# A change to a kernel

A Trainium2 kernel in raw Bass. Each change is traced through the code before it is run; then its result is given, and at the end why.

## The inputs

From the reference program:

~~~python
D_MODEL = 1024
BATCH = 1
SEQ = 512
DEPTH = 2
PLE_DIM = 256
RET_HEADS = 4
RET_DK = 128
RET_DV = 128
RET_CHUNK = 128
POOL_WINDOWS = (2, 4, 8, 16)
POOL_GROUP = 128
POOL_WIDTH = len(POOL_WINDOWS) * POOL_GROUP
AB_IN = RET_HEADS * (2 * RET_DK + 2 * RET_DV) + POOL_WIDTH
AB_MIX = RET_HEADS * RET_DV + POOL_WIDTH
C_HEADS = 16
C_HEAD_DIM = 64
C_Q_RANK = 256
C_KV_RANK = 256
IDX_HEADS = 8
IDX_DIM = 64
IDX_TOPK_MAX = 256
Q_BLOCK = 128
C_IN = C_Q_RANK + C_KV_RANK + IDX_HEADS * IDX_DIM + IDX_DIM + IDX_HEADS
N_GROUPS = 4
EXPERTS_PER_GROUP = 8
N_EXPERTS = N_GROUPS * EXPERTS_PER_GROUP
TOPK_IN_GROUP = 2
EXPERT_FF = 512
MOE_BLOCK = 128
ALPHA = (2.0 * DEPTH) ** 0.25
BETA = (8.0 * DEPTH) ** -0.25
LN_EPS = 1e-5
N_EVEN = (DEPTH + 1) // 2
N_ODD = DEPTH // 2
kernel_name = "hybrid_retention_pool_dsa_hmoe"
~~~

The reference program's inputs, by name, type and shape:

~~~text
x: float32 [1, 512, 1024]
p: float32 [2, 1, 512, 256]
ab_w_in: float32 [1, 1024, 2560]
ret_gn_g: float32 [1, 512]
pool_w: float32 [1, 4, 128, 128]
pool_scale: float32 [1, 512]
ab_w_out: float32 [1, 1024, 1024]
c_w_in: float32 [1, 1024, 1096]
c_q_norm: float32 [1, 256]
c_kv_norm: float32 [1, 256]
c_w_uq: float32 [1, 256, 1024]
c_w_uk: float32 [1, 256, 16, 64]
c_w_uv: float32 [1, 256, 16, 64]
c_w_out: float32 [1, 1024, 1024]
ln1_g: float32 [2, 1024]
ln1_b: float32 [2, 1024]
ln2_g: float32 [2, 1024]
ln2_b: float32 [2, 1024]
moe_w_group: float32 [2, 1024, 4]
moe_b_group: float32 [2, 4]
moe_w_expert: float32 [2, 1024, 32]
moe_b_expert: float32 [2, 32]
moe_w_gu: float32 [2, 32, 1024, 1024]
moe_w_down: float32 [2, 32, 512, 1024]
ple_w_gate: float32 [2, 1024, 1024]
ple_w_proj: float32 [2, 256, 1024]
~~~

## The kernel

This version passes the check below. Parts that the changes do not touch are left out, as marked.

~~~python
from contextlib import ExitStack
import concourse.bass as bass
from concourse import mybir
F32 = mybir.dt.float32
F32R = mybir.dt.float32r
BF16 = mybir.dt.bfloat16
U32 = mybir.dt.uint32
I32 = mybir.dt.int32
ALU = mybir.AluOpType
ACT = mybir.ActivationFunctionType
AX = mybir.AxisListType
P = 128
SEQ = 512
D = 1024
T = SEQ // P
KD = D // P
NB = 512
PLE = 256
# ... lines 19 to 21 left out
AH, HD = 16, 64
RANK = 256
IH = 8
TOPK = min(256, SEQ // 4)
NG, EPG = 4, 8
NE = NG * EPG
FF = 512
SLOTS = 64
# ... lines 30 to 32 left out
ALPHA = 4.0 ** 0.25
# ... lines 34 to 37 left out
def build(nc, A, out):
    ctx = ExitStack()
    ctx.enter_context(nc.allow_non_contiguous_dma(reason="small vectors to one feature per partition"))
    with ctx:
        def sb(name, shape, dt=F32):
            return ctx.enter_context(nc.sbuf_tensor(name, shape, dt))
        def lasting(name):
            return ctx.enter_context(nc.semaphore(name))
# ... lines 46 to 53 left out
            def end():
                for s in Stages.cleared:
                    nc.release_semaphore(s)
                for s in Stages.now:
                    nc.gpsimd.sem_clear(s)
                Stages.now, Stages.cleared = [], Stages.now
        sem = Stages.new
        def dram(name, shape):
            return nc.dram_tensor(name, shape, F32, kind="Internal").ap()
        def three(ap, b):
            return ap.rearrange("p (a b) -> p a b", b=b)
        X = sb("X", [P, T, D])
        w1 = sb("w1", [P, 4096])
        w2 = sb("w2", [P, 4096])
        w3 = sb("w3", [P, 4096])
        w4 = sb("w4", [P, 4096])
        ln_g = sb("ln_g", [P, D])
        ln_b = sb("ln_b", [P, D])
        ident = sb("ident", [P, P])
# ... lines 73 to 84 left out
        PS = ctx.enter_context(nc.psum_tensor("PS", [P, 8, NB], F32))
        x_rows = dram("x_rows", [SEQ, D])
        y_rows = dram("y_rows", [2 * SEQ * 2, NB])
        table = dram("table", [NE * TABLE, 4])
        class Jobs:
            def __init__(self, name, owners):
                self.owners = owners
                self.full = sem(f"{name}_full")
                self.emptied = {o: sem(f"{name}_by_{o}") for o in sorted(set(owners))}
# ... lines 94 to 100 left out
        class Own:
            def __init__(self, eng, name):
                self.eng, self.sem, self.n = eng, sem(name), 0
            def done(self, ins):
                self.n += 1
                ins.then_inc(self.sem, 1)
                self.eng.wait_ge(self.sem, self.n)
            def mark(self, ins):
                self.n += 1
                ins.then_inc(self.sem, 1)
            def wait(self):
                self.eng.wait_ge(self.sem, self.n)
        class Turn:
            def __init__(self, name, bank):
                self.full, self.copied = sem(f"{name}_full"), sem(f"{name}_copied")
                self.bank = bank
            def pe(self, pe, t):
                for k in range(KD):
                    m = pe.transpose(PS[:, self.bank(t) + k // 4, (k % 4) * P:(k % 4 + 1) * P],
                                     X[:, t, k * P:(k + 1) * P], ident[:, :])
                m.then_inc(self.full, 1)
            def act(self, act, t):
                act.wait_ge(self.full, t + 1)
                for u in range(2):
                    act.activation(XT[:, 4 * u:4 * u + 4, t * P:(t + 1) * P], three(PS[:, self.bank(t) + u, :], P),
                                   ACT.Copy).then_inc(self.copied, 1)
            def wait(self, eng, t):
                eng.wait_ge(self.copied, 2 * (t + 1))
        def fetch_sqrt(act):
            act.activation(unread[:, :], eps[:, 0:1], ACT.Sqrt)
# ... lines 131 to 133 left out
            def __init__(self, name):
                self.var, self.std, self.done = sem(f"{name}_var"), sem(f"{name}_std"), sem(f"{name}_done")
                self.name = name
            def dve_stats(self, dve, own, t, c):
                own.mark(dve.bn_stats(stats[:, 2 * t + c, :], X[:, t, c * NB:(c + 1) * NB]))
# ... lines 139 to 148 left out
            def act_tile(self, act, t):
                act.wait_ge(self.var, t + 1)
                act.activation(rstd[:, 8 + t:9 + t], mv[:, t, 1:2], ACT.Sqrt, bias=eps[:, 0:1])\
                   .then_inc(self.std, 1)
# ... lines 153 to 155 left out
        def rows(w, n):
            return w.rearrange("(k p) n -> p k n", p=P)
# ... lines 158 to 164 left out
        s_ln = lasting("s_ln")
# ... lines 166 to 175 left out
        PIECES = [(0, k, k + 2) for k in range(0, KD, 2)] + [(n, k, k + 4) for n in range(1, 5) for k in (0, 4)]
# ... lines 177 to 184 left out
        with ExitStack() as first:
            def early(name, shape, dt=F32):
                return first.enter_context(nc.sbuf_tensor(name, shape, dt))
# ... lines 188 to 211 left out
                def _(pool):
                    pool.memset(ones[:, :], 1.0).then_inc(s_bf, 1)
                    pool.wait_ge(s_const, 80)
                    pool.tensor_copy(tri[:, :], tri32).then_inc(s_bf, 1)
                    pool.wait_ge(s_bf, 2)
# ... lines 217 to 327 left out
        XT = sb("XT", [P, KD, SEQ])
        w_out0 = [three(slim[1][:, :], NB), three(wide[0][:, 0:4096], NB)]
        pair = [(wide[1], slim[0]), (wide[0], slim[1])]
# ... lines 331 to 333 left out
        def load_gu(eng, l, q, e, halves=(0, 1)):
# ... lines 335 to 362 left out
        LAST = [("map", 0), ("map", 1), ("turn", 0), ("map", 2), ("turn", 1), ("map", 3), ("turn", 2), ("turn", 3)]
        mt = Jobs("mixed", ["act"] * len(LAST))
        with nc.Block() as block:
            @block.sync
            def _(sp):
                sp.dma_start(PW, A["pool_w"][0].rearrange("g c d -> c g d")).then_inc(s_pool, 16)
                sp.dma_start(w_out0[0], rows(A["ab_w_out"][0, :, 0:NB], NB)).then_inc(s_wout[0], 16)
                sp.dma_start(w_out0[1], rows(A["ab_w_out"][0, :, NB:D], NB)).then_inc(s_wout[1], 16)
                load_gu(sp, 0, 0, 0)
                load_dn(sp, 0, 0, 0)
# ... lines 373 to 407 left out
            def _(dve):
# ... lines 409 to 437 left out
            def _(act):
# ... lines 439 to 450 left out
        def route_views():
            at, views = [0], {}
            def take(name, *shape, rows=P, dt=F32):
# ... lines 454 to 481 left out
            take("M", T, NE, dt=BF16)
            take("bias", NG + NE)
            take("rows", 2 * NE, dt=U32)
# ... lines 485 to 490 stand in the diff
                take(name, NE * 7, rows=1)
            take("top", 16, rows=1)
            take("start_i", 16, rows=1, dt=I32)
# ... lines 494 to 498 left out
        R = route_views()
        LG_ALL = PS[:, 0:2 * T:2, 0:NG + NE]
        def out_projection(l, mixed, w_halves, w_sems, load_first, then_load):
            n = f"out{l}"
            sums = Jobs(f"{n}_sum", ["dve"] * 8)
            norm = Norm(f"{n}_norm")
            turn = Turn(f"{n}_turn", lambda t: 2 * t)
            s_rows = sem(f"{n}_rows")
            s_wr, s_more, s_empty = sem(f"{n}_router_w"), sem(f"{n}_more"), sem(f"{n}_empty")
            with nc.Block() as block:
                @block.tensor
                def _(pe):
# ... lines 511 to 535 left out
                def _(dve):
                    own = Own(dve, f"{n}_own")
                    dve.wait_ge(s_ln, 64 * l + 32)
                    for t in range(T):
                        for c in range(2):
                            sums.wait_full(dve, 2 * t + c)
                            xs = X[:, t, c * NB:(c + 1) * NB]
# ... lines 543 to 548 left out
                def _(act):
                    fetch_sqrt(act)
                    for t in range(T + 1):
                        if t >= 1:
                            turn.act(act, t - 1)
                        if t < T:
                            norm.act_tile(act, t)
                @block.sync
                def _(sp):
# ... lines 558 to 566 left out
                    sp.dma_start(R["empty"], A["c_empty"]).then_inc(s_empty, 16)
                    sp.wait_ge(s_empty, 16)
                    sp.dma_start(table.rearrange("(p s) c -> p (s c)", p=P), R["empty"]).then_inc(s_empty, 16)
                    for t in range(T):
                        sp.wait_ge(norm.done, t + 1)
                        sp.dma_start(x_rows[t * P:(t + 1) * P, :], X[:, t, :]).then_inc(s_rows, 16)
# ... lines 573 to 578 left out
            Stages.end()
        RK = three(PS[:, 1, 0:T * NE], NE)
# ... lines 581 to 588 stand in the diff
        def over_columns(ap, n):
            return ap.rearrange("p (t o) -> p t o", o=1).broadcast_to([P, ap.shape[1], n])
        def route(l):
# ... lines 592 to 595 left out
            s_zero = sem(f"{n}_zero")
            with nc.Block() as block:
                @block.sync
                def _(sp):
                    load_third_dn(sp, l)
                @block.tensor
                def _(pe):
# ... lines 603 to 616 left out
                def _(act):
# ... lines 618 to 622 left out
                    act.wait_ge(s_diff, 1)
                    act.activation(R["ex"], R["diff"], ACT.Exp).then_inc(s_ex, 1)
# ... lines 625 to 631 stand in the diff
                    G8, es, ef, gf, OH = R["G8"], R["es"], R["ef"], R["gf"], R["OH"]
                    entry = R["entry"]
                    own.mark(dve.memset(G8, -BIG))
                    own.mark(dve.memset(entry, 0.0))
                    own.wait()
# ... lines 637 to 643 left out
                    own.wait()
                    dve.tensor_scalar(R["ngmax"], R["gtop"][:, :, 0], -1.0, None, ALU.mult).then_inc(s_gmax, 1)
                    for t in range(T):
                        own.mark(dve.max_index(R["gidx"][:, t, :], R["gtop"][:, t, :], G8[:, t, :]))
                    own.wait()
# ... lines 649 to 695 left out
                    own.done(dve.tensor_tensor(R["gate"][:, 0, :], R["ex1"], R["gw"], ALU.mult))
                    own.done(dve.tensor_tensor(R["gate"][:, 1, :], R["ex"], R["gate"][:, 0, :], ALU.mult))
                    gates = R["gate"].rearrange("p j t -> p (j t)")
# ... lines 699 to 701 left out
                    own.mark(dve.scalar_tensor_tensor(R["rows"], MP, 2.0,
                                                      half_col[:, 1:2].broadcast_to([P, 2 * NE]), ALU.mult, ALU.add))
                    own.wait()
# ... lines 705 to 707 left out
        xeT = [three(w2[:, 1024:1536], SLOTS), three(w2[:, 1536:2048], SLOTS)]
        sa, ga = w2[:, 2048:2304], w2[:, 2304:2560]
        gT = three(w2[:, 2560:2816], SLOTS)
# ... lines 711 to 716 stand in the diff
            eng.sem_inc(tick, 1)
        def gather(pool, q, index, s):
            pool.indirect_dma_start(out=xg[q], out_offset=None, in_=x_half,
                                    in_offset=bass.IndirectOffsetOnAxis(ap=index, axis=0),
                                    bounds_check=2 * SEQ - 1, oob_is_err=False).then_inc(s, 16)
# ... lines 722 to 763 left out
        def list_further(dve, own, s_gates, s_place):
            ef = R["ef"]
            dve.wait_ge(s_gates, 1)
            own.mark(dve.tensor_copy(R["gate_of"], GP))
            own.done(dve.scalar_tensor_tensor(three(R["place_f"], T), ef, float(TABLE), R["pos"],
                                              ALU.mult, ALU.add))
            dve.tensor_copy(R["place"], R["place_f"]).then_inc(s_place, 1)
# ... lines 771 to 783 left out
        class Further:
            def __init__(self, l):
                names = ("listed", "meta", "idx", "gath", "turn", "xe", "gu_in", "dn_in", "gu", "silu", "gated",
                         "gturn", "gt", "dn", "y", "scat", "sp", "dve", "pool", "pool_end", "pe", "act")
                self.s = {k: (lasting if k in ("gath", "scat") else sem)(f"more{l}_{k}") for k in names}
                self.l = l
# ... lines 790 to 850 left out
            def act(self, act, count):
                s = self.s
                def body(i):
                    act.wait_ge(s["turn"], i + 1)
                    copy_gathered(act, 1).then_inc(s["xe"], 1)
                    act.wait_ge(s["gu"], i + 1)
                    silu(act, 1).then_inc(s["silu"], 1)
                    act.wait_ge(s["dn"], i + 1)
# ... lines 859 to 867 stand in the diff
                if isinstance(i, int) and i < 2:
                    return {(0, 0): (0, 0), (1, 0): (1, 0), (0, 1): (None, 0), (1, 1): (0, 1)}[q, i]
# ... lines 870 to 874 left out
            s_gu, s_silu, s_gated, s_gturn = both("gu"), both("silu"), both("gated"), both("gturn")
            sp_tick, pool_tick = sem(f"{n}_sp_tick"), sem(f"{n}_pool_tick")
# ... lines 877 to 882 stand in the diff
                    more = further.count(sp)
                    def gu_after(a, e, q, i):
                        wait_alone(sp, s_gu_half[q], i, sp_tick)
                        load_gu(sp, l, a, e, halves=(0,))
                        wait_alone(sp, s_gu[q], i, sp_tick)
                        load_gu(sp, l, a, e, halves=(1,))
                    def dn_after(a, e, q, i):
                        wait_alone(sp, s_dn[q], i, sp_tick)
                        load_dn(sp, l, a, e)
                    gu_after(0, 3, 0, 1)
                    gu_after(1, 4, 1, 1)
# ... lines 894 to 913 stand in the diff
                        if not first:
                            wait_alone(pool, s_turn[q], i, pool_tick)
                        pool.tensor_copy(take1[q], R["taken"][:, bass.ds(expert(q, i), 1)])\
# ... lines 917 to 919 left out
                    def put_rows(q, i):
                        wait_alone(pool, s_y[q], i + 1, pool_tick)
                        pool.tensor_copy(put1[q], R["put"][:, bass.ds(expert(q, i), 1)]).then_inc(s_put[q], 1)
                        wait_alone(pool, s_put[q], i + 1, pool_tick)
# ... lines 924 to 938 stand in the diff
                            pool.indirect_dma_start(
                                out=table, out_offset=bass.IndirectOffsetOnAxis(ap=R["place"][:, c:c + 1], axis=0),
                                in_=R["entry"][:, c, :], in_offset=None).then_inc(s_tab, 16)
# ... lines 942 to 944 left out
                def _(pe):
                    def turn(q, i):
                        pe.wait_ge(s_gath[q], 16 * i + 16)
                        turn_gathered(pe, q).then_inc(s_turn[q], 1)
                    def up(q, i):
                        a, loads = area(q, i)
                        pe.wait_ge(s_xe[q], i + 1)
                        for half, done in enumerate((s_gu_half, s_gu)):
# ... lines 953 to 956 left out
                            gate_up(pe, q, third_gu if a is None else gu_of[a], half).then_inc(done[q], 1)
                    def back(q, i):
                        pe.wait_ge(s_gated[q], i + 1)
                        turn_gated(pe, q).then_inc(s_gturn[q], 1)
                    def out(q, i, first=False):
                        a, loads = area(q, i)
# ... lines 963 to 965 left out
                        else:
                            pe.wait_ge(dn_in[l][a], 16 * loads + 16)
                        if first:
                            pe.wait_ge(s_place, 1)
                        else:
                            pe.wait_ge(s_y[q], i)
                        down(pe, q, third_dn if a is None else dn_of[a]).then_inc(s_dn[q], 1)
# ... lines 973 to 978 stand in the diff
                            out(1, i - 1, first=isinstance(i, int) and i == 1)
                        back(0, i)
                        turn(1, i)
                        up(1, i)
                        out(0, i, first)
                        back(1, i)
                    turn(0, 0)
                    pair_of(0, first=True)
# ... lines 987 to 997 stand in the diff
                        act.wait_ge(s_turn[q], i + 1)
                        copy_gathered(act, q).then_inc(s_xe[q], 1)
                    def gate(q, i, first=False):
                        act.wait_ge(s_gu[q], i + 1)
# ... lines 1002 to 1006 left out
                    def scale(q, i, first=False):
                        act.wait_ge(s_dn[q], i + 1)
                        if first:
                            act.wait_ge(s_place, 1)
                        else:
                            act.wait_ge(s_scat[q], 16 * i)
                        act.activation(ys[q], PS[:, 6 + q, :], ACT.Copy,
                                       scale=R["gate_of"][:, bass.ds(expert(q, i), 1)]).then_inc(s_y[q], 1)
                    def pair_of(i, first=False):
# ... lines 1016 to 1020 left out
                        scale(0, i, first)
                    take(0, 0)
                    pair_of(0, first=True)
# ... lines 1024 to 1037 stand in the diff
                        if q == 1:
                            dve.wait_ge(s_dn[0], i + 1)
# ... lines 1040 to 1201 stand in the diff
        WIT = w4[HD:HD + IH, 1088:1600]
        UQ, UK = three(slim[0][:, 0:2048], D), three(slim[0][:, 2048:4096], D)
# ... lines 1204 to 1215 left out
        SLOPE = [2.0 ** (-8.0 * (h + 1) / AH) for h in range(AH)]
        SEL = list(range(1, T))
# ... lines 1218 to 1225 left out
        s_cgain, s_dist = lasting("s_cgain"), lasting("s_dist")
        def load_latent_weights(sp):
# ... lines 1228 to 1235 stand in the diff
        def latents():
            n = "lat"
            s_full, s_sq, s_rms, s_cq = sem(f"{n}_full"), sem(f"{n}_sq"), sem(f"{n}_rms"), sem(f"{n}_cq")
# ... lines 1239 to 1244 left out
            up = Jobs(f"{n}_up", ["act"] * 24)
            units = [(t, 2 * c + u) for c in range(IH // 2) for t in SEL for u in range(2)]
            per_chunk = 2 * len(SEL)
            with nc.Block() as block:
                @block.sync
                def _(sp):
                    sp.dma_start(three(wide[0][:, :], D), rows(A["c_w_out"][0], D)).then_inc(s_cwout, 16)
                    sp.dma_start(DIST, A["c_dist"]).then_inc(s_dist, 16)
                @block.tensor
                def _(pe):
# ... lines 1255 to 1320 left out
                def _(act):
# ... lines 1322 to 1424 left out
                def _(pool):
                    for n_, t in enumerate(SEL):
                        pool.wait_ge(s_acc, len(units) - per_chunk + 2 * n_ + 2)
                        d = IS[t][:, t * P:(t + 1) * P]
                        pool.affine_select(out=d, in_=d, compare_op=ALU.is_ge, fill=LOWEST, base=0,
                                           pattern=[[-1, P]], channel_multiplier=1).then_inc(s_mask, 1)
                        pool.wait_ge(s_mask, n_ + 1)
# ... lines 1432 to 1441 left out
        def attention():
            n = "att"
            ORDER = tuple(range(T - 1, -1, -1))
# ... lines 1445 to 1451 left out
            s_pt, s_pv = sem(f"{n}_pt"), sem(f"{n}_pv")
            s_ptc = [sem(f"{n}_ptc_{e}") for e in ("act", "dve")]
# ... lines 1454 to 1463 left out
            with nc.Block() as block:
                @block.tensor
                def _(pe):
# ... lines 1467 to 1507 left out
                def _(dve):
# ... lines 1509 to 1533 left out
                def _(act):
# ... lines 1535 to 1548 left out
                def _(pool):
                    for i in range(N):
                        if divider[i] == 0:
                            pool.wait_ge(s_r, i + 1)
                            g = LG[i % LGS][:, 0:width[units[i][0]]]
# ... lines 1554 to 1560 stand in the diff
                if l == 1:
                    load_gu(sp, 1, 0, 0)
# ... lines 1563 to 1565 left out
        def after_out(l):
            def then_load(sp, sums):
                sums.wait_full(sp, 7)
                load_gu(sp, l, 1, 1)
                load_dn(sp, l, 1, 1)
# ... lines 1571 to 1578 stand in the diff
            load_indexer_weights(sp)
            load_ln(sp, A["ln1_g"][1], A["ln1_b"][1], s_ln)
        def store_tiles(sp, s_done):
            for t in range(T):
                sp.wait_ge(s_done, 2 * t + 2)
                sp.dma_start(out[0, t * P:(t + 1) * P, :], X[:, t, :]).then_inc(s_out, 16)
# ... lines 1585 to 1629 left out
~~~

## The check

Each version is built for the chip and then run in the instruction-level simulator with its race detector on. The run must end, and the outputs must be finite and agree with the reference within bounds. A version can fail by a data race, a semaphore race, a deadlock, NaN or inf, wrong values, a read of memory that it has not written, or a refusal by the build. The simulator fills memory that was never written with NaN and refuses most reads of bytes that still belong to an earlier tile. The race detector takes semaphore waits and drains, with what follows from them, as order. Queue order serves between TensorE's matmuls and transposes, except in the row-tile case below; on another engine it does not order a compute instruction's write after an earlier compute instruction's read, whatever the distance. It also counts as data races, when nothing orders them, two engines on one PSUM bank and 32-partition quadrant, reads included; two matmuls from different row tiles of one tiling mode into one bank and quadrant; and two Pool instructions in which different Q7 cores both read or both write the same 16 partitions, the cores being counted from each operand's start partition. A wait on an engine's compute instruction covers its earlier compute instructions. Most reads of SBUF or PSUM bytes last written under another tensor's name are refused, padding included.

## Change 1, to the kernel above

~~~diff
--- before.py
+++ after.py
@@ -485,6 +485,8 @@
             views["taken"], views["put"] = views["rows"][:, 0:NE], views["rows"][:, NE:2 * NE]
             take("gate_of", NE)
             take("empty", NB)
+            views["last"] = three(views["empty"], P)
+            take("zeros", NB)
             for name in ("cnt",):
                 take(name, NE, rows=1)
             for name in ("more_key", "more_min", "flags", "keys"):
@@ -581,8 +583,8 @@
         CP = PS[0:1, 3, 0:NE]
         MP = PS[:, 5, 0:2 * NE]
         GP = PS[:, 7, 0:NE]
-        RS = three(w2[:, 1024:1024 + 2 * T * P], P)
-        VALUES = three(w2[:, 3072:3072 + 2 * T * 2 * NE], 2 * NE)
+        RS = three(w2[:, 3072:3072 + 2 * T * P], P)
+        VALUES = three(w2[:, 1024:1024 + 2 * T * 2 * NE], 2 * NE)
         GATES = three(w2[:, 2048:2048 + 2 * T * NE], NE)
         def over_tiles(ap, n):
             return ap.rearrange("p (o e) -> p o e", o=1).broadcast_to([P, n, ap.shape[1]])
@@ -625,7 +627,8 @@
                 @block.gpsimd
                 def _(pool):
                     pool.memset(w2[:, 0:1024], 0.0).then_inc(s_zero, 1)
-                    pool.wait_ge(s_zero, 1)
+                    pool.memset(R["zeros"], 0.0).then_inc(s_zero, 1)
+                    pool.wait_ge(s_zero, 2)
                 @block.vector
                 def _(dve):
                     own = Own(dve, f"{n}_own")
@@ -711,6 +714,7 @@
         take1 = [w2[:, 2816 + q:2817 + q].bitcast(U32) for q in range(2)]
         put1 = [w2[:, 2820 + q:2821 + q].bitcast(U32) for q in range(2)]
         meta1 = w2[:, 2824:2828]
+        put_none = w2[:, 2830:2831].bitcast(U32)
         ys = [w2[:, 3072:3584], w2[:, 3584:4096]]
         def wait_alone(eng, semaphore, value, tick):
             eng.wait_ge(semaphore, value)
@@ -859,9 +863,198 @@
                     act.wait_ge(s["meta"], 32 * i + 32)
                     act.activation(ys[1], PS[:, 7, :], ACT.Copy, scale=meta1[:, 2:3]).then_inc(s["y"], 1)
                 self.run(act, count, body, s["act"])
-        def experts(l, then_load):
+        PWP, Y0, Y1 = three(w3[:, :], NB), three(w4[:, :], D), three(pair[1][1][:, :], D)
+        spare = XT[:, :, :].rearrange("p k s -> p (k s)")
+        WP, PTOK, PTR = three(spare[:, 0:2 * D], D), three(spare[:, 2 * D:3 * D], PLE), three(spare[:, 3 * D:4 * D], SEQ)
+        sig = [w2[:, b * NB:(b + 1) * NB] for b in range(4)]
+        WG = three(pair[1][0][:, :], D)
+        def place_last(dve, own, e, placed):
+            OH, W = R["OH"], R["last"]
+            for t in range(T):
+                own.mark(dve.tensor_scalar(W[:, t, :], RS[:, t, :], OH[:, t, e:e + 1], None, ALU.mult))
+            own.wait()
+            for t in range(T):
+                own.mark(dve.scalar_tensor_tensor(W[:, t, :], RS[:, T + t, :], OH[:, T + t, e:e + 1], W[:, t, :],
+                                                  ALU.mult, ALU.add))
+            own.wait()
+            dve.sem_inc(placed, 1)
+        class Side:
+            def __init__(self, l):
+                self.l = l
+                self.loaded, self.full, self.copied = lasting(f"side{l}_in"), sem(f"side{l}_full"), sem(f"side{l}_copied")
+                self.jobs = [("turn", g) for g in range(4)] + [("last", g) for g in range(2)] \
+                    + [("map", g) for g in range(4 * T)]
+            def load(self, eng):
+                eng.dma_start(WP, rows(A["ple_w_proj"][self.l], D)).then_inc(self.loaded, 16)
+                eng.dma_start(PTOK, A["p"][self.l, 0].rearrange("(t p) c -> p t c", p=P)).then_inc(self.loaded, 16)
+            def of(self, place):
+                return range(2 * place, min(2 * place + 2, len(self.jobs)))
+            def half(self, j):
+                return PS[:, 4 + j % 2, 2 * P:4 * P]
+            def pe(self, pe, place, placed):
+                for j in self.of(place):
+                    kind, g = self.jobs[j]
+                    if j == 0:
+                        pe.wait_ge(self.loaded, 32)
+                    if (kind, g) == ("last", 0):
+                        pe.wait_ge(placed, 1)
+                    if j >= 2:
+                        pe.wait_ge(self.copied, j - 1)
+                    for u in range(2):
+                        o = self.half(j)[:, u * P:(u + 1) * P]
+                        if kind == "turn":
+                            k, t = g // 2, 2 * (g % 2) + u
+                            m = pe.transpose(o, PTOK[:, t, k * P:(k + 1) * P], ident[:, :])
+                        elif kind == "last":
+                            m = pe.transpose(o, R["last"][:, 2 * g + u, :], ident[:, :])
+                        else:
+                            t, c = g // 4, g % 4
+                            m = pe.matmul(self.half(j), PTR[:, u, t * P:(t + 1) * P],
+                                          WP[:, u, c * 2 * P:(c + 1) * 2 * P], start=(u == 0), stop=(u == 1))
+                    m.then_inc(self.full, 1)
+            def dve(self, dve, place):
+                for j in self.of(place):
+                    kind, g = self.jobs[j]
+                    dve.wait_ge(self.full, j + 1)
+                    if kind == "turn":
+                        o = PTR[:, g // 2, (g % 2) * 2 * P:(g % 2 + 1) * 2 * P]
+                    elif kind == "last":
+                        o = R["last"][:, 2 * g:2 * g + 2, :].rearrange("p t c -> p (t c)")
+                    else:
+                        o = PWP[:, g // 2, (g % 2) * 2 * P:(g % 2 + 1) * 2 * P]
+                    dve.tensor_copy(o, self.half(j)).then_inc(self.copied, 1)
+            def wait_all(self, eng):
+                eng.wait_ge(self.copied, len(self.jobs))
+        class Injection:
+            def __init__(self, l, s_wg, loads, after_tile, turn_after):
+                n = f"inj{l}"
+                self.l, self.s_wg, self.loads, self.after_tile = l, s_wg, loads, after_tile
+                self.s_y = [sem(f"{n}_y{t}") for t in range(T)]
+                self.s_mixed, self.s_added = sem(f"{n}_mixed"), sem(f"{n}_added")
+                self.s_unit, self.s_sig, self.s_done = sem(f"{n}_unit"), sem(f"{n}_sig"), sem(f"{n}_done")
+                self.norm = Norm(f"{n}_norm")
+                self.turn = Turn(f"{n}_turn", lambda t: 0)
+                self.turn2 = Turn(f"{n}_turn2", lambda t: 0) if turn_after else None
+                self.own = None
+                self.n = n
+            def mix_bank(self, t):
+                return 2 + 2 * min(t, 2)
+            def gate_bank(self, u):
+                return 2 + u % 4
+            def sp(self, sp, last_weights_read):
+                y_tok = y_rows.rearrange("(j t u) c -> j t (u c)", j=2, u=2)
+                for t in range(T):
+                    for j, Y in enumerate((Y0, Y1)):
+                        sp.dma_start(Y[:, t, :], y_tok[j, t * P:(t + 1) * P, :]).then_inc(self.s_y[t], 16)
+                    if t in (1, 2):
+                        cs = slice((t - 1) * NB, t * NB)
+                        sp.dma_start(WG[:, :, cs], rows(A["ple_w_gate"][self.l, :, cs], NB))\
+                          .then_inc(self.s_wg[t - 1], 16)
+                last_weights_read()
+                self.loads(sp, self.norm)
+                self.after_tile(sp, self.s_done)
+            def pe(self, pe):
+                norm, turn, turn2 = self.norm, self.turn, self.turn2
+                def mix(t):
+                    if t == 3:
+                        pe.wait_ge(self.s_added, 3)
+                    for u in range(2):
+                        us = slice(u * SLOTS, (u + 1) * SLOTS)
+                        m = pe.matmul(PS[:, self.mix_bank(t) + u, :], R["last"][us, t, :], ys[0][us, :],
+                                      start=True, stop=True)
+                    m.then_inc(self.s_mixed, 1)
+                def gates(u):
+                    if u >= 4:
+                        pe.wait_ge(self.s_sig, u - 3)
+                    t, c = u // 2, u % 2
+                    if t == 0:
+                        pe.wait_ge(self.s_wg[c], 16)
+                    for k in range(KD):
+                        m = pe.matmul(PS[:, self.gate_bank(u), :], XT[:, k, t * P:(t + 1) * P],
+                                      WG[:, k, c * NB:(c + 1) * NB], start=(k == 0), stop=(k == KD - 1))
+                    m.then_inc(self.s_unit, 1)
+                def turn_back(t):
+                    if turn2:
+                        turn.wait(pe, T - 1)
+                        if t >= 1:
+                            turn2.wait(pe, t - 1)
+                        pe.wait_ge(self.s_done, 2 * t + 2)
+                        turn2.pe(pe, t)
+                for t in range(3):
+                    mix(t)
+                pe.wait_ge(norm.done, 1)
+                turn.pe(pe, 0)
+                for t in range(T):
+                    turn.wait(pe, t)
+                    gates(2 * t)
+                    if t + 1 < T:
+                        pe.wait_ge(norm.done, t + 2)
+                        turn.pe(pe, t + 1)
+                    else:
+                        turn_back(1)
+                    gates(2 * t + 1)
+                    if t == 0:
+                        mix(3)
+                    if t == T - 2:
+                        turn_back(0)
+                turn_back(2)
+                turn_back(3)
+            def act(self, act):
+                norm, turn, turn2 = self.norm, self.turn, self.turn2
+                fetch_sqrt(act)
+                norm.act_tile(act, 0)
+                turn.act(act, 0)
+                norm.act_tile(act, 1)
+                def gate(u):
+                    act.wait_ge(self.s_unit, u + 1)
+                    if u >= 4:
+                        act.wait_ge(self.s_done, u - 3)
+                    act.activation(sig[u % 4], PS[:, self.gate_bank(u), :], ACT.Sigmoid).then_inc(self.s_sig, 1)
+                for t in range(T):
+                    if t + 1 < T:
+                        turn.act(act, t + 1)
+                    if t + 2 < T:
+                        norm.act_tile(act, t + 2)
+                    gate(2 * t)
+                    if t == T - 1 and turn2:
+                        turn2.act(act, 1)
+                    gate(2 * t + 1)
+                    if t == T - 2 and turn2:
+                        turn2.act(act, 0)
+                if turn2:
+                    turn2.act(act, 2)
+                    turn2.act(act, 3)
+            def dve(self, dve):
+                norm = self.norm
+                own = Own(dve, f"{self.n}_own")
+                dve.wait_ge(s_ln, 64 * self.l + 64)
+                for t in range(T + 2):
+                    if t < T:
+                        dve.wait_ge(self.s_y[t], 32)
+                        own.done(dve.scalar_tensor_tensor(X[:, t, :], X[:, t, :], ALPHA, Y0[:, t, :],
+                                                          ALU.mult, ALU.add))
+                        own.done(dve.tensor_tensor(X[:, t, :], X[:, t, :], Y1[:, t, :], ALU.add))
+                        dve.wait_ge(self.s_mixed, t + 1)
+                        b = self.mix_bank(t)
+                        own.mark(dve.tensor_tensor(X[:, t, :], X[:, t, :],
+                                                   PS[:, b:b + 2, :].rearrange("p u c -> p (u c)"), ALU.add))
+                        own.wait()
+                        dve.sem_inc(self.s_added, 1)
+                        for c in range(2):
+                            norm.dve_stats(dve, own, t, c)
+                        norm.dve_tile(dve, own, t)
+                    if t >= 2:
+                        for c in range(2):
+                            u = 2 * (t - 2) + c
+                            dve.wait_ge(self.s_sig, u + 1)
+                            own.done(dve.tensor_tensor(sig[u % 4], sig[u % 4], PWP[:, u, :], ALU.mult))
+                            xs = X[:, t - 2, c * NB:(c + 1) * NB]
+                            dve.tensor_tensor(xs, xs, sig[u % 4], ALU.add).then_inc(self.s_done, 1)
+        def experts(l, inj):
             n = f"moe{l}"
             PAIRS = NE // 2
+            BESIDE = PAIRS - 6
+            LAST = NE - 1
             def expert(q, i):
                 return 2 * i + q
             def area(q, i):
@@ -877,6 +1070,9 @@
             s_tab, s_place = lasting(f"{n}_tab"), sem(f"{n}_place")
             further, s_gates = Further(l), sem(f"{n}_gates")
             s_gt, s_dn, s_y, s_put, s_scat = both("gt"), both("dn"), both("y"), both("put"), both("scat", lasting)
+            s_none, s_blank, s_place_of_last = sem(f"{n}_none"), lasting(f"{n}_blank"), sem(f"{n}_place_of_last")
+            s_last = sem(f"{n}_last")
+            side = Side(l)
             with nc.Block() as block:
                 @block.sync
                 def _(sp):
@@ -894,20 +1090,32 @@
                     dn_after(0, 3, 0, 1)
                     dn_after(1, 4, 1, 1)
                     gu_after(0, 5, 1, 2)
-                    with sp.Fori(3, PAIRS) as i:
+                    sp.wait_ge(s_dn[0], 2)
+                    side.load(sp)
+                    with sp.Fori(3, PAIRS - 1) as i:
                         gu_after(1, 2 * i, 0, i)
                         dn_after(0, 2 * i - 1, 1, i - 1)
                         gu_after(0, 2 * i + 1, 1, i)
                         dn_after(1, 2 * i, 0, i)
-                    dn_after(0, NE - 1, 1, PAIRS - 1)
-                    sp.wait_ge(s_gu[0], PAIRS)
-                    sp.wait_ge(s_dn[0], PAIRS)
-                    then_load(sp)
+                    gu_after(1, LAST - 1, 0, PAIRS - 1)
+                    dn_after(0, LAST - 2, 1, PAIRS - 2)
+                    dn_after(1, LAST - 1, 0, PAIRS - 1)
+                    gu_after(0, LAST, 1, PAIRS - 1)
+                    dn_after(0, LAST, 1, PAIRS - 1)
                     def areas_and_table():
                         sp.wait_ge(s_gu[1], PAIRS)
                         sp.wait_ge(s_dn[1], PAIRS)
                         sp.wait_ge(s_tab, 16 * 2 * T)
                     further.sp(sp, more, areas_and_table)
+                    sp.wait_ge(s_gu[0], PAIRS)
+                    sp.wait_ge(s_dn[0], PAIRS)
+                    sp.wait_ge(s_scat[0], 16 * PAIRS)
+                    sp.wait_ge(s_scat[1], 16 * (PAIRS - 1))
+                    sp.wait_ge(s_blank, 16)
+                    def last_weights_read():
+                        sp.wait_ge(s_gu[1], PAIRS)
+                        sp.wait_ge(s_dn[1], PAIRS)
+                    inj.sp(sp, last_weights_read)
                 @block.gpsimd
                 def _(pool):
                     def take_rows(q, i, first=False):
@@ -924,15 +1132,20 @@
                         scatter(pool, q, put1[q], s_scat[q])
                     take_rows(0, 0, first=True)
                     take_rows(1, 0, first=True)
+                    pool.tensor_copy(put_none, R["put"][:, LAST:LAST + 1]).then_inc(s_none, 1)
+                    pool.wait_ge(s_none, 1)
+                    pool.indirect_dma_start(out=y_rows, out_offset=bass.IndirectOffsetOnAxis(ap=put_none, axis=0),
+                                            in_=R["zeros"], in_offset=None, bounds_check=4 * SEQ - 1,
+                                            oob_is_err=False).then_inc(s_blank, 16)
                     more = further.count(pool)
                     with pool.Fori(0, PAIRS - 1) as i:
                         for q in range(2):
                             take_rows(q, i + 1)
                             put_rows(q, i)
-                    for q in range(2):
-                        put_rows(q, PAIRS - 1)
-                    for q in range(2):
-                        pool.wait_ge(s_scat[q], 16 * PAIRS)
+                    put_rows(0, PAIRS - 1)
+                    pool.wait_ge(s_scat[0], 16 * PAIRS)
+                    pool.wait_ge(s_scat[1], 16 * (PAIRS - 1))
+                    pool.wait_ge(s_blank, 16)
                     def fill_table():
                         pool.wait_ge(s_place, 1)
                         for c in range(2 * T):
@@ -973,6 +1186,21 @@
                     for u in range(2 * T):
                         m = pe.matmul(GP, RS[:, u, :], GATES[:, u, :], start=(u == 0), stop=(u == 2 * T - 1))
                     m.then_inc(s_gates, 1)
+                    def pair_beside(i):
+                        turn(0, i)
+                        side.pe(pe, 2 * (i - BESIDE), s_place_of_last)
+                        up(0, i)
+                        out(1, i - 1)
+                        back(0, i)
+                        turn(1, i)
+                        if i + 1 < PAIRS:
+                            side.pe(pe, 2 * (i - BESIDE) + 1, s_place_of_last)
+                            up(1, i)
+                            out(0, i)
+                        else:
+                            out(0, i)
+                            up(1, i)
+                        back(1, i)
                     def pair_of(i, first=False):
                         up(0, i)
                         if not first:
@@ -987,11 +1215,17 @@
                     turn(0, 1)
                     pair_of(1)
                     more = further.count(pe)
-                    with pe.Fori(2, PAIRS) as i:
+                    with pe.Fori(2, BESIDE) as i:
                         turn(0, i)
                         pair_of(i)
+                    for i in range(BESIDE, PAIRS):
+                        pair_beside(i)
                     out(1, PAIRS - 1)
                     further.pe(pe, more)
+                    side.wait_all(pe)
+                    pe.wait_ge(s_y[0], PAIRS)
+                    pe.wait_ge(s_last, 1)
+                    inj.pe(pe)
                 @block.scalar
                 def _(act):
                     def take(q, i):
@@ -1024,14 +1258,27 @@
                     take(0, 1)
                     pair_of(1)
                     more = further.count(act)
-                    with act.Fori(2, PAIRS) as i:
+                    with act.Fori(2, PAIRS - 1) as i:
                         take(0, i)
                         pair_of(i)
-                    scale(1, PAIRS - 1)
+                    i = PAIRS - 1
+                    take(0, i)
+                    gate(0, i)
+                    scale(1, i - 1)
+                    take(1, i)
+                    scale(0, i)
+                    gate(1, i)
+                    act.wait_ge(s_dn[1], PAIRS)
+                    act.wait_ge(s_scat[0], 16 * PAIRS)
+                    act.activation(ys[0], PS[:, 7, :], ACT.Copy, scale=R["gate_of"][:, LAST:LAST + 1])\
+                       .then_inc(s_last, 1)
                     further.act(act, more)
+                    inj.act(act)
                 @block.vector
                 def _(dve):
-                    def one(q, i, first=False):
+                    def one(q, i, first=False, beside=None):
+                        if beside is not None:
+                            side.dve(dve, beside)
                         dve.wait_ge(s_silu[q], i + 1)
                         times_up(dve, q).then_inc(s_gated[q], 1)
                         dve.wait_ge(s_gturn[q], i + 1)
@@ -1040,162 +1287,21 @@
                         elif not first:
                             dve.wait_ge(s_dn[1], i)
                         copy_gated(dve, q).then_inc(s_gt[q], 1)
-                    list_further(dve, Own(dve, f"{n}_own"), s_gates, s_place)
+                    own = Own(dve, f"{n}_own")
+                    list_further(dve, own, s_gates, s_place)
+                    place_last(dve, own, LAST, s_place_of_last)
                     dve.sem_inc(further.s["listed"], 1)
                     one(0, 0, first=True)
                     one(1, 0, first=True)
                     more = further.count(dve)
-                    with dve.Fori(1, PAIRS) as i:
+                    with dve.Fori(1, BESIDE) as i:
                         one(0, i)
                         one(1, i)
-                    further.dve(dve, more, lambda: dve.wait_ge(s_scat[1], 16 * PAIRS))
-            Stages.end()
-        Y0, Y1 = three(w3[:, :], D), three(w4[:, :], D)
-        PTOK = three(pair[1][1][:, 2 * D:2 * D + T * PLE], PLE)
-        PTR = three(w1[:, 1024:2048], SEQ)
-        sig = [w1[:, 2048 + b * NB:2048 + (b + 1) * NB] for b in range(4)]
-        PWP = three(w2[:, :], NB)
-        def load_injection(eng, l, s_wp):
-            eng.dma_start(three(pair[1][1][:, 0:2 * D], D), rows(A["ple_w_proj"][l], D)).then_inc(s_wp, 16)
-            eng.dma_start(PTOK, A["p"][l, 0].rearrange("(t p) c -> p t c", p=P)).then_inc(s_wp, 16)
-        def injection(l, s_wg, s_wp, loads, after_tile, turn_after):
-            n = f"inj{l}"
-            wg, wp = three(pair[1][0][:, :], D), three(pair[1][1][:, 0:2 * D], D)
-            s_y = [sem(f"{n}_y{t}") for t in range(T)]
-            s_pt, s_ptc = sem(f"{n}_pt"), sem(f"{n}_ptc")
-            s_pw, s_pwc = sem(f"{n}_pw"), sem(f"{n}_pwc")
-            EARLY = 6
-            s_unit, s_sig, s_done = sem(f"{n}_unit"), sem(f"{n}_sig"), sem(f"{n}_done")
-            norm = Norm(f"{n}_norm")
-            turn = Turn(f"{n}_turn", lambda t: 0)
-            turn2 = Turn(f"{n}_turn2", lambda t: 0) if turn_after else None
-            y_tok = y_rows.rearrange("(j t u) c -> j t (u c)", j=2, u=2)
-            U = 2 * T
-            with nc.Block() as block:
-                @block.sync
-                def _(sp):
-                    for t in range(T):
-                        for j, Y in enumerate((Y0, Y1)):
-                            sp.dma_start(Y[:, t, :], y_tok[j, t * P:(t + 1) * P, :]).then_inc(s_y[t], 16)
-                        if t in (1, 2):
-                            cs = slice((t - 1) * NB, t * NB)
-                            sp.dma_start(wg[:, :, cs], rows(A["ple_w_gate"][l, :, cs], NB)).then_inc(s_wg[t - 1], 16)
-                    sp.wait_ge(s_pt, 1)
-                    loads(sp, norm)
-                    after_tile(sp, s_done)
-                @block.tensor
-                def _(pe):
-                    def project(u):
-                        if u >= 6:
-                            pe.wait_ge(s_pwc, u - 5)
-                        t, c = u // 2, u % 2
-                        for k in range(2):
-                            m = pe.matmul(PS[:, 2 + u % 6, :], PTR[:, k, t * P:(t + 1) * P],
-                                          wp[:, k, c * NB:(c + 1) * NB], start=(k == 0), stop=(k == 1))
-                        m.then_inc(s_pw, 1)
-                    pe.wait_ge(s_wp, 32)
-                    for k in range(2):
-                        for t in range(T):
-                            m = pe.transpose(PS[:, 2 + k, t * P:(t + 1) * P], PTOK[:, t, k * P:(k + 1) * P],
-                                             ident[:, :])
-                    m.then_inc(s_pt, 1)
-                    pe.wait_ge(s_ptc, 2)
-                    for u in range(EARLY):
-                        project(u)
-                    def gates(u):
-                        if u < 6:
-                            pe.wait_ge(s_pwc, min(u + 7, U))
-                        else:
-                            pe.wait_ge(s_sig, u - 5)
-                        t, c = u // 2, u % 2
-                        if t == 0:
-                            pe.wait_ge(s_wg[c], 16)
-                        for k in range(KD):
-                            m = pe.matmul(PS[:, 2 + u % 6, :], XT[:, k, t * P:(t + 1) * P],
-                                          wg[:, k, c * NB:(c + 1) * NB], start=(k == 0), stop=(k == KD - 1))
-                        m.then_inc(s_unit, 1)
-                    def turn_back(t):
-                        if turn2:
-                            turn.wait(pe, T - 1)
-                            if t >= 1:
-                                turn2.wait(pe, t - 1)
-                            pe.wait_ge(s_done, 2 * t + 2)
-                            turn2.pe(pe, t)
-                    pe.wait_ge(norm.done, 1)
-                    turn.pe(pe, 0)
-                    for u in range(EARLY, U):
-                        project(u)
-                    for t in range(T):
-                        turn.wait(pe, t)
-                        gates(2 * t)
-                        if t + 1 < T:
-                            pe.wait_ge(norm.done, t + 2)
-                            turn.pe(pe, t + 1)
-                        else:
-                            turn_back(1)
-                        gates(2 * t + 1)
-                        if t == T - 2:
-                            turn_back(0)
-                    turn_back(2)
-                    turn_back(3)
-                @block.scalar
-                def _(act):
-                    fetch_sqrt(act)
-                    def keep(units):
-                        for u in units:
-                            act.wait_ge(s_pw, u + 1)
-                            act.activation(PWP[:, u, :], PS[:, 2 + u % 6, :], ACT.Copy).then_inc(s_pwc, 1)
-                    act.wait_ge(s_pt, 1)
-                    act.activation(PTR[:, 0, :], PS[:, 2, :], ACT.Copy).then_inc(s_ptc, 1)
-                    keep(range(3))
-                    norm.act_tile(act, 0)
-                    keep(range(3, EARLY))
-                    turn.act(act, 0)
-                    keep(range(EARLY, U))
-                    norm.act_tile(act, 1)
-                    def gate(u):
-                        act.wait_ge(s_unit, u + 1)
-                        if u >= 4:
-                            act.wait_ge(s_done, u - 3)
-                        act.activation(sig[u % 4], PS[:, 2 + u % 6, :], ACT.Sigmoid).then_inc(s_sig, 1)
-                    for t in range(T):
-                        if t + 1 < T:
-                            turn.act(act, t + 1)
-                        if t + 2 < T:
-                            norm.act_tile(act, t + 2)
-                        gate(2 * t)
-                        if t == T - 1 and turn2:
-                            turn2.act(act, 1)
-                        gate(2 * t + 1)
-                        if t == T - 2 and turn2:
-                            turn2.act(act, 0)
-                    if turn2:
-                        turn2.act(act, 2)
-                        turn2.act(act, 3)
-                @block.vector
-                def _(dve):
-                    own = Own(dve, f"{n}_own")
-                    dve.wait_ge(s_pt, 1)
-                    dve.tensor_copy(PTR[:, 1, :], PS[:, 3, :]).then_inc(s_ptc, 1)
-                    dve.wait_ge(s_ln, 64 * l + 64)
-                    for t in range(T + 2):
-                        if t < T:
-                            dve.wait_ge(s_y[t], 32)
-                            own.done(dve.scalar_tensor_tensor(X[:, t, :], X[:, t, :], ALPHA, Y0[:, t, :],
-                                                              ALU.mult, ALU.add))
-                            own.done(dve.tensor_tensor(X[:, t, :], X[:, t, :], Y1[:, t, :], ALU.add))
-                            for c in range(2):
-                                norm.dve_stats(dve, own, t, c)
-                            norm.dve_tile(dve, own, t)
-                        if t == 2:
-                            dve.wait_ge(s_pwc, U)
-                        if t >= 2:
-                            for c in range(2):
-                                u = 2 * (t - 2) + c
-                                dve.wait_ge(s_sig, u + 1)
-                                own.done(dve.tensor_tensor(sig[u % 4], sig[u % 4], PWP[:, u, :], ALU.mult))
-                                xs = X[:, t - 2, c * NB:(c + 1) * NB]
-                                dve.tensor_tensor(xs, xs, sig[u % 4], ALU.add).then_inc(s_done, 1)
+                    for i in range(BESIDE, PAIRS):
+                        for q in range(2):
+                            one(q, i, beside=2 * (i - BESIDE) + q)
+                    further.dve(dve, more, lambda: dve.wait_ge(s_scat[1], 16 * (PAIRS - 1)))
+                    inj.dve(dve)
             Stages.end()
         CW = three(wide[1][:, :], D)
         WKI = three(w4[:, 0:KD * (HD + IH)], HD + IH)
@@ -1228,8 +1334,8 @@
             sp.dma_start(CW, rows(A["c_w_in"][0, :, 0:D], D)).then_inc(s_cw, 16)
             sp.dma_start(UQ, rows(A["c_w_uq"][0], D)).then_inc(s_up, 16)
             sp.dma_start(UK, rows(A["c_w_uk"][0].rearrange("c h d -> c (h d)"), D)).then_inc(s_up, 16)
+        def load_indexer_weights(sp):
             sp.dma_start(UV, rows(A["c_w_uv"][0].rearrange("c h d -> c (h d)"), D)).then_inc(s_uv, 16)
-        def load_indexer_weights(sp):
             sp.dma_start(WKI, rows(A["c_w_in"][0, :, D:D + HD + IH], HD + IH)).then_inc(s_ki, 16)
             sp.dma_start(gains[:, 8:10], A["c_q_norm"][0].rearrange("(k p) -> p k", p=P)).then_inc(s_cgain, 16)
             sp.dma_start(gains[:, 10:12], A["c_kv_norm"][0].rearrange("(k p) -> p k", p=P)).then_inc(s_cgain, 16)
@@ -1554,7 +1660,6 @@
                             pool.tensor_scalar(g, g, rden[:, i:i + 1], 1.0, ALU.mult, ALU.mult).then_inc(s_n[0], 1)
             Stages.end()
         s_wg = [[lasting(f"s_wg{l}{c}") for c in range(2)] for l in range(2)]
-        s_wp = [lasting(f"s_wp{l}") for l in range(2)]
         s_out = lasting("s_out")
         def before_out(l):
             def load_first(sp):
@@ -1571,8 +1676,7 @@
             return then_load
         def layer_end(l, loads, after_tile, turn_after):
             route(l)
-            experts(l, lambda sp: load_injection(sp, l, s_wp[l]))
-            injection(l, s_wg[l], s_wp[l], loads, after_tile, turn_after)
+            experts(l, Injection(l, s_wg[l], loads, after_tile, turn_after))
         def next_layer_loads(sp, norm):
             load_latent_weights(sp)
             sp.wait_ge(norm.done, T)
~~~

### Trace

1. Inventory.
- Views: "last" aliases "empty" as [P,4,128]; new "zeros" [P,512].
- RS moves to w2[3072:4096], VALUES to w2[1024:1536].
- route: a second Pool memset; the wait becomes 2.
- put_none at w2[2830].
- Injection block removed. New place_last, Side (banks 4 and 5, columns 256:512; XT as WP, PTOK, PTR; w3 as PWP) and Injection (Y0=w4, Y1=pair[1][1], WG=pair[1][0], sig=w2[0:2048]).
- experts: new semaphores; sp peels its last pair and runs side.load; Pool blanks rows of expert 31 and drops its scatter.
- PE: pair_beside for i=10..15. act: peeled last pair and s_last. DVE: place_last, side copies, inj.dve.
- UV load moved; s_wp removed.

2. Does moved RS meet ys? RS is 2·4·128 = 1024 columns, exactly ys[0] and ys[1]. GP's matmuls read RS, and `list_further` waits s_gates before s_place; act's first scale waits s_place. place_last reads RS after s_place, however. Act also needs s_dn[0] ≥ 1. The down matmul needs gT, which DVE writes in `one(0,0)`, after place_last's `own.wait()`. PE's wait on s_gt is in left-out lines, but its existing role is to deliver gT, so this suspicion does not carry a finding. VALUES is 512 columns and overlays xeT[0] only; GATES ends at 2304.

3. Side's counts. Jobs: 4 + 2 + 16 = 22. `of(place)` takes two, so places 0..10 cover 0..21 and place 11 is empty. PE: i=10 does places 0 and 1; i=15 does place 10 only. DVE: places 0..11, the last empty. `wait_all` needs 22, delivered by 22 copies. Each job writes 256 columns; "map" g has t=g//4, c=g%4 and lands in PWP[:, g//2] halves, matching u=2t+c//2. No deadlock appears: job 2 needs copied ≥ 1, and DVE copies place 0 before waiting on silu.

4. Weight areas. From i=3 on, even experts load to area 1 and odd ones to area 0. The peeled sp tail loads gu 30 to area 1, gu 31 to area 0 and the matching dn areas. Before inj.sp, `sp.wait_ge(s_gu[0], PAIRS)` and `s_dn[0]` free area 1, where WG and Y1 lie. side.load waits s_dn[0] ≥ 2, i.e. expert 2, the user of the third area. Whether third_dn lies in XT is in left-out lines.

5. PSUM banks of the pair loop. Printed: down uses PS[:, 6+q]. xeT[q] holds 512 columns, one full bank per q for turn_gathered. sa and ga are 256 columns on 128 partitions, so gate plus up need 512 columns per q, and gT (4·64) needs 256 for turn_gated. That totals banks 0,1 (gathered turn), 6,7 (down), and 1536 columns over banks 2..5. The 512 columns left are exactly what `half` takes: `PS[:, 4 + j % 2, 2 * P:4 * P]`. The natural reading is turn_gated(q) in bank 4+q, columns 0:256. The helpers themselves are left out, so other layouts are tried in step 8.

6. Is a Side write ordered after DVE's copy_gated read of the same bank? Under the checker, disjoint columns do not help: two engines on one bank and quadrant count as a race, as the Trainium skill's "PSUM — Partial Sum Buffer" also states for the hardware.
First trip, i=10. PE has just done back(1,9), which increments s_gturn[1] to 10 and releases DVE's `copy_gated(dve, 1)` on bank 5. PE then runs turn(0,10), waiting only s_gath[0] ≥ 176, and side.pe(place 0). Job 0 waits loaded ≥ 32 and writes bank 4. Job 1 waits nothing (`if j >= 2`) and writes bank 5. The consumer that needs s_gt[1] is out(1,9), which pair_beside places after the side jobs. So the transpose into bank 5 and the DVE read of bank 5 have no edge.
Could the gather chain supply one? take_rows(0,10) waits s_turn[0]; the Pool's preceding puts wait s_y[1] ≥ 9, which implies s_dn[1] of pair 8, not pair 9. No.

7. Second place of the same trip: back(0,10) writes bank 4, then turn(1,10), then job 2 writes bank 4 after waiting copied ≥ 1. DVE's order is side copies of place 0, times_up(0), copy_gated(0) from bank 4. copied ≥ 1 covers only the first copy; out(0,10), the one needing s_gt[0], comes after. Unordered again. Middle trip, i=12: place 4 holds jobs 8 and 9; job 9 waits copied ≥ 8, which is place 3's copy, made before copy_gated(1,11). Same gap. At i=15 job 21 waits copied ≥ 20, before copy_gated(1,14). Same gap. By contrast back(0,i) after the side copies is ordered, through s_gated raised later in the DVE queue.

8. Other layouts. A single bank for both gated turns (4 or 5): one of jobs 4k, 4k+1 meets copy_gated(1,i-1). "Up" halves in banks 4+q: side.pe is directly followed by up(0,i), which waits s_xe[0] from act, while DVE still copies job 4k from bank 4; no printed wait orders them. Gathered turns in 4+q: act's copy is awaited only by up, after the side jobs. Only banks 4 and 5 idle otherwise, or a wait in the left-out lines 953 to 956, would change this; the first contradicts the column budget, and the second sits after the side jobs.

9. Remaining places. Injection banks: mix 2-3, 4-5, 6-7, 6-7; gates 2..5. gates(0) follows norm.done 1, which follows DVE's read of banks 2,3; gates(2) follows norm.done 2; mix(3) waits s_added 3. The two mix matmuls use different row tiles (rows 0 and 64) but different banks. XT is overwritten by turn.act only after `side.wait_all(pe)`. sig units 0..3 overlay dead xg and xeT. act writes ys[0] after s_scat[0] ≥ 256. R["last"] is rewritten by copies issued after the transposes that read it. The zeros scatter precedes Y loads through s_blank ≥ 16, and s_scat[1] ≥ 240 matches 15 scatters. Operands look legal: Pool touches no PSUM, and VectorE takes one PSUM input.

10. Weighing. The addressing, counts and injection hold. The fault met first is in the experts block at i=10: Side's PE write into bank 5 (or 4) beside a DVE read of the same bank, with the s_gt wait coming later. It depends on the inferred bank of the gated turn, yet each alternative placement leaves a similar gap. The forecast is a PSUM bank race reported by the detector.

Verdict before the run: it fails with a data race (chance of passing: 27 in 100).

### Result

The version failed with a data race.

~~~text
PsumBankConflict: PSUM bank conflict (core 0): PE WRITE(PS) and the earlier DVE READ(PS) both use PSUM bank 5, partitions 0-31, and nothing orders them: the earlier instruction is DVE instruction #274 and engine PE is only synchronized with DVE instructions through #273.
Prior Instruction I-3193 : DVE TensorCopy wait:S[moe0_dn0]>=R[DVE_tmp_3182] out=[dt.float32@w2_set+2560:[[4096, 128], [64, 2], [128, 2], [1, 64]]] in=[dt.float32@PS_set+2560:[[4096, 128], [1, 256]]]  update:S[moe0_gt1]++1
Current Instruction I-2184 :  PE Matmult out=[dt.float32@PS_set+2816:[[4096, 128], [1, 128]]] in=[dt.float32@ident_set:[[128, 128], [1, 128]], dt.float32@XT_set+2560:[[4096, 128], [1, 128]]] start_tensor_calc=True stop_tensor_calc=True is_transpose=True tile_size=(128, 128) tile_position=(0, 0) 
~~~

## Trying a fix

Step 6 found this: DVE #274 is `copy_gated(dve, 1)` (update `moe0_gt1`), while PE, at PS+2816, is job 1's transpose, both in bank 5. Step 7's bank 4 gap is the same slip. Each needs its own `s_gt` wait before its `side.pe`.

~~~diff
--- before.py
+++ after.py
@@ -1189,4 +1189,5 @@
                     def pair_beside(i):
                         turn(0, i)
+                        pe.wait_ge(s_gt[1], i)
                         side.pe(pe, 2 * (i - BESIDE), s_place_of_last)
                         up(0, i)
@@ -1195,4 +1196,5 @@
                         turn(1, i)
                         if i + 1 < PAIRS:
+                            pe.wait_ge(s_gt[0], i + 1)
                             side.pe(pe, 2 * (i - BESIDE) + 1, s_place_of_last)
                             up(1, i)
~~~

At an even place `s_gt[1] >= i` covers the last bank 5 read; at an odd place `s_gt[0] >= i + 1` covers bank 4. Both copies need only turns and down matmuls that PE issued before the wait, so no deadlock is expected. The remaining risk is a fault hidden so far in the new injection, in `last` over `empty`, or in memory named by left-out lines; a pass is somewhat likelier than not. Chance of passing: 66 in 100.

The patched version passed the check.

The run confirms that both waits together pass; neither was run alone, so the bank 4 wait is unproven, and nothing was run on a chip. They cure the fault. The overlap of the side jobs with the gated copies goes, and each place's job on the other bank waits too. The forecast's "need only turns and down matmuls" is false: `dve.wait_ge(s_silu[q], i + 1)` also needs the gate and up matmuls, issued earlier.

## Why change 1 failed

A TensorE write needs an order after VectorE's last read of the same PSUM bank and quadrant, even at disjoint columns. The message states that rule. Before the change, by the column budget that step 5 infers for the left-out helpers, nothing used the spare halves of banks 4 and 5 in this loop: the next PE write to such a bank was `back` for the same q, issued after the `out` that, likely in left-out lines, waits for the copy. A chip would be exposed too: the PSUM page measures `PSUM_COLLISION` for such a pair when the two coincide.

The trace in hindsight. Step 6 decided it, and its order of events holds. Steps 5 and 8 inferred the gated turn's bank from a column budget because the helper is left out; the read at PS+2560, 256 columns wide, settles bank 5 for q=1. Bank 4 for q=0 is likely by symmetry.

Step 7's second gap, job 2 on bank 4 after `copied` ≥ 1, was not reported. Given bank 4 for q=0, it follows from the printed order, and the patched version guards it as well. Recounted: 22 jobs, 176, 256 and 240 all hold.

To carry over. When new TensorE work is put into the free columns of a PSUM bank inside a pipelined loop, check that the new write is ordered after the other engine's last access to that bank and quadrant, and that this order does not come only at a later consumer.
